# A change to a kernel

A Trainium2 kernel in Tile. Each change is traced through the code before it is run; then its result is given, and at the end why.

## The inputs

From the reference program:

~~~python
D_MODEL = 1024
BATCH = 1
SEQ = 256
DEPTH = 2
GRID_W = 64
CTX_LEN = 256
HEAD_DIM = 64
N_MIXERS = 4
GROUP_W = D_MODEL // N_MIXERS
MIX_W = N_MIXERS * GROUP_W
A_HEADS = GROUP_W // HEAD_DIM
A_KV_HEADS = A_HEADS // 2
WINDOW = 128
WIN_BLOCK = 128
B_HEADS = GROUP_W // HEAD_DIM
NB_ROWS = 8
NB_COLS = 16
NB_KEY_COLS = 2 * NB_COLS
CONV_W = 3
D_HEADS = GROUP_W // HEAD_DIM
SCAN_CHUNK = 64
LB_FLOOR = 1e-20
ROPE_THETA = 10000.0
AXIS_DIM = HEAD_DIM // 2
PEER_HEADS = 8
PEER_NKEYS = 128
PEER_EXPERTS = PEER_NKEYS * PEER_NKEYS
PEER_DQ = D_MODEL // 4
PEER_TOPK = 16
PEER_TOKEN_BLOCK = 128
N_MOD = 6
EPS = 1e-6
MASK_VALUE = -1e30
SPLIT_SIZES = (A_HEADS * HEAD_DIM, A_KV_HEADS * HEAD_DIM, A_KV_HEADS * HEAD_DIM,
               B_HEADS * HEAD_DIM, B_HEADS * HEAD_DIM, B_HEADS * HEAD_DIM,
               GROUP_W, GROUP_W, GROUP_W,
               GROUP_W, GROUP_W, GROUP_W, GROUP_W, GROUP_W)
IN_W = sum(SPLIT_SIZES)
_drawn_inputs = setup_inputs
def setup_inputs(seed: int = 0) -> dict:
    key = jax.random.key(seed)
    ks = jax.random.split(key, 21)
    nrm = lambda k, shape, s: jax.random.normal(k, shape, jnp.float32) * s
    return {
        'x': nrm(ks[0], (BATCH, SEQ, D_MODEL), 1.0),
        'c': nrm(ks[1], (BATCH, D_MODEL), 1.0),
        'ctx': nrm(ks[2], (BATCH, CTX_LEN, D_MODEL), 1.0),
        'c_ctx': nrm(ks[3], (D_MODEL,), 1.0),
        'w_mod': nrm(ks[4], (DEPTH, D_MODEL, N_MOD * D_MODEL), 0.5 * D_MODEL ** -0.5),
        'b_mod': nrm(ks[5], (DEPTH, N_MOD * D_MODEL), 0.02),
        'norm_mix': 1.0 + nrm(ks[6], (DEPTH, D_MODEL), 0.02),
        'norm_ffn': 1.0 + nrm(ks[7], (DEPTH, D_MODEL), 0.02),
        'w_in': nrm(ks[8], (DEPTH, D_MODEL, IN_W), D_MODEL ** -0.5),
        'conv_w': nrm(ks[9], (DEPTH, CONV_W, GROUP_W), CONV_W ** -0.5),
        'attn_sink': nrm(ks[10], (DEPTH, A_HEADS), 0.5),
        'na_rpb': nrm(ks[11], (DEPTH, B_HEADS, 2 * NB_ROWS - 1, 2 * NB_COLS - 1), 0.1),
        'lb_logits': nrm(ks[12], (DEPTH, GROUP_W), 0.5),
        'group_norm': 1.0 + nrm(ks[13], (DEPTH, MIX_W), 0.02),
        'w_out': nrm(ks[14], (DEPTH, MIX_W, D_MODEL), MIX_W ** -0.5),
        'peer_wq': nrm(ks[15], (DEPTH, D_MODEL, PEER_HEADS * PEER_DQ), D_MODEL ** -0.5),
        'peer_k1': nrm(ks[16], (DEPTH, PEER_NKEYS, PEER_DQ // 2), (PEER_DQ // 2) ** -0.5),
        'peer_k2': nrm(ks[17], (DEPTH, PEER_NKEYS, PEER_DQ // 2), (PEER_DQ // 2) ** -0.5),
        'peer_u': nrm(ks[18], (DEPTH, PEER_EXPERTS, D_MODEL), D_MODEL ** -0.5),
        'peer_v': nrm(ks[19], (DEPTH, PEER_EXPERTS, D_MODEL), PEER_HEADS ** -0.5),
        'final_norm': 1.0 + nrm(ks[20], (D_MODEL,), 0.02),
    }
def setup_inputs(seed=0):
    import zlib
    import numpy as np
    out = dict(_drawn_inputs(seed))
    spreads = {}
    factors = {'norm_mix': 4.002,
     'norm_ffn': 4.656,
     'attn_sink': 8.0,
     'na_rpb': 8.0,
     'group_norm': 4.936,
     'final_norm': 2.962}
    for name, (base, spread) in spreads.items():
        noise = np.random.default_rng([zlib.crc32(name.encode()), seed]).standard_normal(out[name].shape)
        drawn = base * np.exp(spread * noise) if base else spread * noise
        out[name] = jnp.asarray(drawn.astype(out[name].dtype))
    for name, factor in factors.items():
        out[name] = (out[name] * factor).astype(out[name].dtype)
    return out
~~~

## The kernel

This version passes the check below. Parts that the changes do not touch are left out, as marked.

~~~python
import math
from contextlib import ExitStack
import numpy as np
import concourse.bass as bass
import concourse.tile as tile
from concourse import mybir
F32 = mybir.dt.float32
F32R = mybir.dt.float32r
BF16 = mybir.dt.bfloat16
I32 = mybir.dt.int32
U32 = mybir.dt.uint32
U8 = mybir.dt.uint8
AF = mybir.ActivationFunctionType
ALU = mybir.AluOpType
AX = mybir.AxisListType
PSUM = bass.MemoryType.PSUM
DRAM = bass.MemoryType.DRAM
P = 128
D = 1024
KT = 8
C = 256
T = 512
DEPTH = 2
EPS = 1e-6
NEG = -1e30
LOG_FLOOR = math.log(1e-20)
NE = 128
NHEAD = 8
TOPK = 16
SIZES = (256, 128, 128, 256, 256, 256, 256, 256, 256, 256, 256, 256, 256, 256)
NAMES = ("aq", "ak", "av", "bq", "bk", "bv", "cx", "cb", "cc", "dq", "zf", "zb", "di", "dg")
SLABS = ("dq", "zf", "zb", "di", "aq", "akv", "bq", "bk", "bv", "cx", "cc", "cb", "dg")
WIDE = ("di", "bv", "dg")
LEVELS = (64, 32, 16, 8, 4, 2, 1)
REGIONS = ((0, 1, 16), (1, 2, 8), (2, 4, 5), (4, 8, 3), (8, 16, 1))
NCAND = sum((a1 - a0) * nb for a0, a1, nb in REGIONS)
SMALL = ([("cT", (KT, 2))]
         + [(f"{n}{l}", s) for l in range(DEPTH)
            for n, s in (("b_mod", (6, KT)), ("norm_mix", (KT,)), ("norm_ffn", (KT,)), ("group_norm", (KT,)),
                         ("conv_w", (2, 3)), ("sink", (4,)))]
         + [("fin", (KT,)), ("lb", (2, 2)), ("ident", (P,)), ("ones", (P,)), ("iota", (P,))])
FIRST = np.r_[0:D, D + 768:2 * D]
TABLES = "natural_log_exp_and_others"
ORDERS = (('d_z:0', 'd_z:1', 'd_q', 'd_in', 'consts', 'a_proj', 'd_level:0', 'd_level:5', 'd_level:4', 'd_level:2', 'd_level:1', 'd_level:3', 'd_level:6', 'd_states:0', 'd_level:7', 'a_attn:3', 'd_states:1', 'a_attn:0', 'b_q', 'd_out', 'a_attn:2', 'b_v', 'b_k', 'b_attn:3', 'a_attn:1', 'd_gate', 'b_attn:2', 'b_attn:0', 'd_norm', 'b_attn:1', 'c_x', 'c_c', 'a_norm', 'b_norm', 'c_b'), ('consts', 'd_z:0', 'd_in', 'd_z:1', 'd_q', 'a_proj', 'd_level:0', 'd_level:3', 'd_states:0', 'd_level:1', 'd_level:7', 'a_attn:2', 'd_level:4', 'a_attn:3', 'd_level:5', 'd_level:2', 'd_states:1', 'd_level:6', 'd_out', 'b_k', 'd_gate', 'b_v', 'b_q', 'b_attn:2', 'a_norm', 'b_attn:3', 'c_x', 'c_c', 'c_b', 'd_norm', 'b_norm'))
HIGH = ('ssvsssssssssvsssvsssvssssv', 'vvvvvvsvvvsssvvsvsvvsssssv')
LOW = ('vvvgvvgvgvgvvvgvvvgggvvggv', 'gvgvvvgvgvgvgggvvggvgvvggg')
FIRST_SLABS = (("zf", 0), ("zf", 1), ("zb", 0))
NSP0 = 36
HELD = (0, 2, 4, 6)
NROW = 5
LOOK = 4
SPQ = (1.0, 1.0)
SPG = (0.5, 4.0)
LKT = 2
LKV = 1
SPX = ((0, 2), (0, 0))
LOWQ = ('g', 'g')
LOWU = ('g', 'g')
LOWV = (("vv", "gg"), ("vv", "vv"))
GATED = (1, 4)
VALUES = (5, 0)
USTAGE = 0
MANUAL = {getattr(mybir.EngineType, e) for e in ("DVE", "Pool", "Activation", "PE")}
POOLS = "v"
PLAN = ((1, 0, 0, 0, 1, 0, 0, 4), (0, 0, 0, 0, 0, 1, 0, 1))
EARLY = (16,)
LATER = (0,)
EARLYB = 3
MANG = None
MODS0 = 60
NSP1 = 88
MODS1 = (5,)
TICK1 = (8, 4, 3)
ND = 3
SPLITG = ('f', 's')
def _columns():
    start = dict(zip(NAMES, np.cumsum((0,) + SIZES[:-1]).tolist()))
    cols = {n: np.arange(start[n], start[n] + s) for n, s in zip(NAMES, SIZES)}
    heads = cols["aq"].reshape(4, 64)
    cols["aq"] = heads[[0, 2, 1, 3]].reshape(-1)
    cols["akv"] = np.concatenate([cols["ak"], cols["av"]])
    return np.concatenate([cols[n] for n in SLABS])
def _constants():
    out = {}
    t = np.arange(C)
    inv = np.float32(10000.0) ** (-np.arange(0, 32, 2, dtype=np.float32) / np.float32(32))
# ... lines 87 to 102 left out
    i = np.arange(P)[None, :]
    lm = np.zeros((P, len(LEVELS) + 1, P), np.int32)
    for n, s in enumerate(LEVELS):
        lm[:, n] = (j // (2 * s) == i // (2 * s)) & ((j // s) != (i // s))
    lm[:, -1] = i == j
# ... lines 108 to 112 left out
def _rpb_index():
    qc = np.arange(64)
    win0 = np.clip(qc - 8, 0, 48)
    kc = np.arange(64)
    ok = (kc[None, :] >= win0[:, None]) & (kc[None, :] < win0[:, None] + 16)
    dcol = np.clip(kc[None, :] - qc[:, None], -15, 15) + 15
    r = np.arange(4)
    drow = r[None, :] - r[:, None] + 7
    return drow, dcol, ok
def _layout(inp):
    a = {}
    f = lambda v: np.ascontiguousarray(v)
    xT = np.concatenate([inp["ctx"][0], inp["x"][0]], 0).T
    a["xT"] = f(xT.reshape(KT, P, T).transpose(1, 0, 2))
    cT = np.stack([inp["c_ctx"], inp["c"][0]], -1)
    small = {"cT": cT.reshape(KT, P, 2).transpose(1, 0, 2)}
# ... lines 129 to 139 left out
    small["lb"] = inp["lb_logits"].reshape(DEPTH, 2, P).transpose(2, 1, 0)
    small["ident"] = np.eye(P, dtype=np.float32)
    small["ones"] = np.ones((P, P), np.float32)
    small["iota"] = np.tile(np.arange(P, dtype=np.float32), (P, 1))
    assert [(n, x.shape[1:]) for n, x in small.items()] == list(SMALL)
    a["small"] = f(np.concatenate([x.reshape(P, -1) for x in small.values()], 1))
    w = inp["w_in"][:, :, _columns()]
# ... lines 147 to 163 left out
class Kernel:
    def __init__(self, tc, A, out, dbg=None):
        self.tc, self.nc, self.A, self.out = tc, tc.nc, A, out
        self.dbg = dbg or (lambda *a: None)
        self.n = 0
        self.nsplit = 0
        self.nslab = 0
        self.nmm = 3
        self.shared = {}
    def nm(self, s):
        self.n += 1
        return f"{s}_{self.n}"
    def t(self, pool, shape, dt=F32, tag=None, bufs=None):
        pool, bufs = self.shared.get(tag, (pool, bufs))
        kw = {} if bufs is None else {"bufs": bufs}
        return pool.tile(shape, dt, tag=tag, name=self.nm(tag), **kw)
    def split(self, pool, w, tag, bufs, low="gpsimd", high="scalar"):
        nc = self.nc
        h = self.t(pool, list(w.shape), F32R, tag + "H", bufs)
        lo = self.t(pool, list(w.shape), F32R, tag + "L", bufs)
        if high == "scalar":
            nc.scalar.activation(h, w, AF.Copy)
        else:
            nc.vector.tensor_copy(h, w)
        e = nc.gpsimd if low == "gpsimd" else nc.vector
        e.tensor_tensor(lo, w, h.bitcast(F32), op=ALU.subtract)
        return h, lo
    def mm3(self, ps, lhs, rhs, start=True, stop=True, skip=False):
        nc = self.nc
        n = len(lhs)
        seq = [(lhs[k][m], rhs[k][0]) for k in range(n) for m in range(2)] + [(lhs[k][0], rhs[k][1]) for k in range(n)]
        for m, (x, y) in enumerate(seq):
            nc.tensor.matmul(ps, x, y, start=start and m == 0, stop=stop and m == len(seq) - 1, skip_group_check=skip)
# ... lines 197 to 207 left out
        self.ident, self.ones, self.iota = (self.small[n] for n in ("ident", "ones", "iota"))
# ... lines 209 to 215 left out
    def mixer_consts(self, pool):
        nc, A = self.nc, self.A
        m = self.t(pool, [P, len(LEVELS) + 1, P], I32, tag="big")
        nc.sync.dma_start(m, A["lmask"])
        self.lmask = self.t(pool, [P, len(LEVELS) + 1, P], U8, tag="lmask")
        nc.gpsimd.tensor_copy(self.lmask, m)
        self.cos = self.t(pool, [P, C], tag="cos")
        nc.sync.dma_start(self.cos, A["cos"])
        self.sin = self.t(pool, [P, C], tag="sin")
        nc.sync.dma_start(self.sin, A["sin"])
    def silu_c(self, pool):
        nc = self.nc
        c = self.small["cT"]
        a = self.t(pool, [P, KT, 2], tag="cv1")
        l1 = self.t(pool, [P, KT, 2], tag="cv2")
        self.sc = self.t(pool, [P, KT, 2], tag="silu_c")
        self.sigmoid(a, l1, c)
        nc.vector.tensor_tensor(self.sc, c, a, op=ALU.mult)
    def sigmoid(self, out, tmp, z, tmp2=None):
        nc = self.nc
        nc.scalar.activation(tmp, z, AF.Abs)
        nc.scalar.activation(tmp, tmp, AF.Exp, scale=-1.0)
        nc.scalar.activation(tmp, tmp, AF.Ln, bias=self.one)
        nc.vector.scalar_tensor_tensor(out, z, 0.0, tmp, op0=ALU.min, op1=ALU.subtract)
        nc.scalar.activation(out, out, AF.Exp)
    def silu_rows(self, pool, pspool, tag):
        nc = self.nc
        rows = self.t(pool, [P, 2, D], tag="silu_rows", bufs=1)
        for v in range(2):
            for h in range(2):
                ps = self.t(pspool, [P, 4, P], tag=tag)
                for k in range(4):
                    nc.tensor.matmul(ps[:, k, :], self.sc[:, h * 4 + k, v:v + 1].to_broadcast([P, P]), self.ident,
                                     start=True, stop=True)
                nc.scalar.activation(rows[:, v, h * 512:h * 512 + 512], ps.rearrange("p k n -> p (k n)"), AF.Copy)
        return rows
    def mod_rows(self, l, m, d, modt, rows, pool=None, tag="wraw", bufs=None, streams=(0, 1), junk=None):
        nc = self.nc
        w = self.t(pool, [P, KT, P], tag=tag, bufs=bufs).rearrange("p k n -> p (k n)")
        nc.sync.dma_start(w, self.A["w_modT"][l, m, d])
        for v in streams:
            j = self.t(junk, [P, T], tag="modj" if junk else "t2").bitcast(BF16)
            nc.vector.tensor_tensor_reduce(j, w, rows[:, v, :], 1.0, self.bmod[l][:, m, d:d + 1],
                                           op0=ALU.mult, op1=ALU.add, accum_out=modt[m][d // 4][:, d % 4, v:v + 1])
    def mod_first(self, c0, n, m, d0, modt, pool, pspool):
        nc = self.nc
        ws = []
# ... lines 263 to 268 left out
        ps = self.t(pspool, [2, 512], tag="mm")
# ... lines 270 to 276 left out
        nc.vector.tensor_tensor(modt[m][d0 // 4][:, d0 % 4:d0 % 4 + nd], pt[:, :nd], b, op=ALU.add)
    def fold_norm(self, modt, m, h, norm, v=0):
        x = modt[m][h][:, :, v:]
        self.nc.vector.scalar_tensor_tensor(x, x, 1.0, norm[:, h * 4:h * 4 + 4].unsqueeze(2).to_broadcast(list(x.shape)),
                                            op0=ALU.add, op1=ALU.mult)
    def rstd_from(self, out, ps, n, eng=None):
        nc = self.nc
        nc.scalar.activation(out, ps, AF.Ln, scale=1.0 / n, bias=self.eps)
        nc.scalar.activation(out, out, AF.Exp, scale=-0.5)
    def norm_start(self):
        self.sqsum = self.t(None, [P, T], tag="t2")
        self.rstd = self.t(None, [P, T], tag="rstd")
    def sumsq(self, k, c, psp, tag, eng=None):
        nc = self.nc
        if k == 0:
            nc.scalar.activation(self.sqsum[:, c], self.xT[:, k, c], AF.Square)
            return
        sq = self.t(None, [P, T], tag="t2")
        nc.scalar.activation(sq[:, c], self.xT[:, k, c], AF.Square)
        if k < KT - 1:
            (eng or nc.vector).tensor_tensor(self.sqsum[:, c], self.sqsum[:, c], sq[:, c], op=ALU.add)
        else:
            ps = self.t(psp, [P, T], tag=tag)
            nc.tensor.matmul(ps[:, c], self.ones, self.sqsum[:, c], start=True, stop=False)
            nc.tensor.matmul(ps[:, c], self.ones, sq[:, c], start=False, stop=True)
            self.rstd_from(self.rstd[:, c], ps[:, c], D)
    def norm_mod(self, lo, modt, msc, msh, wp):
        nc = self.nc
        H = self.t(None, [P, KT, T], F32R, tag="hH")
        L = self.t(None, [P, KT, T], F32R, tag="hL")
# ... lines 307 to 316 left out
        return H, L
    def halves(self, lo):
        return [(s, slice(max(lo, s * C), s * C + C)) for s in (1, 0) if lo < s * C + C]
    def resid(self, d, src, gate, s, c, off=0):
        x = src[:, c.start - off:c.stop - off]
        self.nc.vector.scalar_tensor_tensor(self.xT[:, d, c], x, gate[d // 4][:, d % 4, s:s + 1],
                                            self.xT[:, d, c], op0=ALU.mult, op1=ALU.add)
    def in_slab(self, l, name, ct):
        e = {"s": "scalar", "v": "vector", "g": "gpsimd"}
        n = self.nslab
        self.nslab += 1
        return self.w_slab(self.A["w_in"][l, SLABS.index(name) * 2 + ct], e[HIGH[l][n % len(HIGH[l])]],
                           (e[LOW[l][n % len(LOW[l])]],))
    def w_slab(self, src, high="vector", low=("gpsimd", "vector")):
        nc = self.nc
        w = self.t(None, [P, KT, P], tag="wraw")
        nc.sync.dma_start(w, src)
        self.nsplit += 1
        return self.split(None, w, "w", None, low=low[self.nsplit % len(low)], high=high)
    def proj(self, w, hx, lo, psp, cut=False):
        ps = self.t(psp, [P, T], tag="mm", bufs=self.nmm)
        for c in ([c for _, c in self.halves(lo)] if cut else [slice(lo, T)]):
            self.mm3(ps[:, c], [(w[0][:, k, :], w[1][:, k, :]) for k in range(KT)],
                     [(hx[0][:, k, c], hx[1][:, k, c]) for k in range(KT)])
        return ps
    def hgrn_lb(self, pool):
        nc = self.nc
        V = nc.vector
# ... lines 345 to 347 left out
        V.tensor_tensor(lg, lg, mx.unsqueeze(2).to_broadcast([P, 2, 2]), op=ALU.subtract)
# ... lines 349 to 354 left out
        V.tensor_tensor(lg, lg, ls.unsqueeze(2).to_broadcast([P, 2, 2]), op=ALU.subtract)
# ... lines 356 to 361 left out
        V.tensor_tensor(amc, a, c, op=ALU.subtract)
# ... lines 363 to 367 left out
    def gates(self, l, z, ct, k_out, G_out, rev, pool):
        nc = self.nc
        V, S = nc.vector, nc.scalar
# ... lines 371 to 373 left out
        S.activation(a, a, AF.Exp, scale=-1.0)
        S.activation(a, a, AF.Ln, bias=self.one)
        V.scalar_tensor_tensor(ls, z, 0.0, a, op0=ALU.min, op1=ALU.subtract)
        u = self.t(pool, [P, T], tag="t2")
        V.tensor_tensor(u, ls, z, op=ALU.subtract)
# ... lines 379 to 387 left out
        V.scalar_tensor_tensor(a, ls, amc, mx, op0=ALU.min, op1=ALU.subtract)
        S.activation(a, a, AF.Exp)
        S.activation(a, a, AF.Ln, bias=self.one)
        V.tensor_tensor(a, a, mx, op=ALU.add)
# ... lines 392 to 399 left out
        V, S, Gp = nc.vector, nc.scalar, nc.gpsimd
# ... lines 401 to 439 left out
    def hgrn_level(self, n, at, l, q, k, G, pool, psp):
        nc = self.nc
        V, S, Gp = nc.vector, nc.scalar, nc.gpsimd
# ... lines 443 to 445 left out
        KB = self.t(pool, [P, 2, T], tag="big")
        QB = self.t(pool, [P, 2, T], tag="big")
        if s == 0:
            Gp.tensor_tensor(KB[:, :, lo:], k[0][:, :, lo:], k[1][:, :, lo:], op=ALU.add)
            Q = q
        else:
# ... lines 452 to 469 left out
            Q = QB
        for t0 in range(lo // P, 4, 2):
# ... lines 472 to 478 left out
            for hh in range(2):
# ... lines 480 to 483 left out
                else:
                    V.copy_predicated(dst, self.lmask[:, n].unsqueeze(1).to_broadcast([P, 4, P]), src)
    def hgrn_out(self, at, di, dirs, psp):
        nc = self.nc
        def o(tt, hh):
# ... lines 489 to 501 left out
    def attention(self, name, l, qT, kx, kc, v, heads, tt, y, pool, psp, mask=None, sink=None):
        nc = self.nc
        V, S = nc.vector, nc.scalar
# ... lines 505 to 539 left out
        for h, (qi, ki, half, vc) in enumerate(heads):
# ... lines 541 to 543 left out
            PT = self.t(pool, [P, 4, P], tag="PT", bufs=2)
# ... lines 545 to 549 left out
    def group_norm(self, y, tts, pool):
        nc = self.nc
        lo = tts[0]
        ss = self.t(pool, [P, 4], tag="ss", bufs=2)
        for tt in tts:
            j = self.t(pool, [P, 256], tag="junk", bufs=1)
            nc.scalar.activation(j, y[:, tt, :], AF.Square, accum_out=ss[:, tt:tt + 1])
        rstd = self.t(pool, [P, 4], tag="rg", bufs=2)
        self.rstd_from(rstd[:, lo:], ss[:, lo:], 256)
        for tt in tts:
            nc.vector.tensor_scalar(y[:, tt, :], y[:, tt, :], rstd[:, tt:tt + 1], None, op0=ALU.mult)
    def y_split(self, l, k, src, lo, yT):
        gn = self.gn[l][:, k:k + 1]
        self.nc.scalar.activation(yT[0][:, k, lo:], src, AF.Copy, scale=gn)
        self.nc.vector.scalar_tensor_tensor(yT[1][:, k, lo:], src, gn, yT[0][:, k, lo:].bitcast(F32),
                                            op0=ALU.mult, op1=ALU.subtract)
    def group_out(self, l, g, y, tts, yT, psp):
        for ct in range(2):
            pt = self.t(psp, [P, T], tag="tr")
            for tt in tts:
                self.nc.tensor.transpose(pt[:, tt * P:(tt + 1) * P], y[:, tt, ct * P:(ct + 1) * P], self.ident)
            self.y_split(l, g * 2 + ct, pt[:, tts[0] * P:], tts[0] * P, yT)
    def mixers(self, l, modt, tick=None, pre=()):
        nc, A, tc = self.nc, self.A, self.tc
        V, S, Gp = nc.vector, nc.scalar, nc.gpsimd
        last = l == DEPTH - 1
        lo = C if last else 0
        tts = list(range(lo // P, 4))
        with ExitStack() as es:
            fp = es.enter_context(tc.tile_pool(name=f"fp{l}", bufs=1))
            psp = es.enter_context(tc.tile_pool(name=f"ps{l}", bufs=2, space=PSUM))
            hx = self.norm_mod(0, modt, 1, 0, fp)
            slabs = list(pre)
            def feat(name, ct, lo):
                w = slabs.pop(0) if slabs else self.in_slab(l, name, ct)
                b.nfeat += 1
                ps = self.proj(w, hx, lo, psp, last and b.nfeat <= 3)
                if tick:
                    ticks(1)
                return ps
            def rows(name, dst, scale=1.0, lo=0):
                for ct in range(2):
                    ps = feat(name, ct, lo)
                    S.activation(dst[:, ct, lo:], ps[:, lo:], AF.Copy, scale=scale)
# ... lines 594 to 607 left out
            def ticks(n):
                b.nslab += n
                tick(b.nslab)
            def tokens(ps, lo, out):
                x = self.t(fp, [P, T], tag="t2")
                S.activation(x[:, lo:], ps[:, lo:], AF.Copy)
                pt = self.t(psp, [P, 4, P], tag="tr")
                for tt in range(lo // P, 4):
                    nc.tensor.transpose(pt[:, tt, :], x[:, tt * P:(tt + 1) * P], self.ident)
                if out is not None:
                    V.tensor_copy(out, pt)
                return pt
# ... lines 620 to 622 left out
            def d_q():
                b.q = self.t(fp, [P, 2, T], tag="dq")
                rows("dq", b.q, lo=lo)
            def d_z(d):
                if d == 0:
                    self.cmask = self.t(fp, [P, T], tag="cmask")
                    nc.sync.dma_start(self.cmask, A["cmask"])
                kk = self.t(fp, [P, 2, T], tag=f"dk{d}")
                gg = self.t(fp, [P, 2, T], tag=f"dG{d}")
                for ct in range(2):
                    self.gates(l, feat(("zf", "zb")[d], ct, 0), ct, kk[:, ct, :], gg[:, ct, :], d == 1, fp)
                b.kd[d], b.Gd[d] = kk, gg
            def consts():
                self.mixer_consts(fp)
            def d_states(d):
                b.states[d] = self.hgrn_states(l, d, b.q, b.kd[d], b.Gd[d], b.di, fp, psp, fp)
            def d_in():
                b.di = self.t(fp, [P, 4, 256], tag="di")
                for n, ps in enumerate(wide("di", 0)):
                    S.activation(b.di[:, n * 2:n * 2 + 2], ps, AF.Copy)
            def d_level(n):
                if n == 0:
                    b.at = self.t(fp, [P, 2, 4, 2, P], tag="attnT")
                self.hgrn_level(n, b.at, l, b.q, b.kd, b.Gd, fp, psp)
            def d_out():
                of = self.hgrn_out(b.at, b.di, [b.states[0], b.states[1]], psp)
                b.yd = self.t(fp, [P, 4, 256], tag="yd")
                for tt in tts:
                    yv = b.yd[:, tt, :].rearrange("p (c h d) -> p h c d", c=2, h=2)
                    for hh in range(2):
                        V.tensor_copy(yv[:, hh], of(tt, hh))
            def d_gate():
                for n, ps in enumerate(wide("dg", lo)):
                    sg, tmp = [self.t(fp, [P, T], tag="t2").rearrange("p (t c) -> p t c", c=256) for _ in range(2)]
                    self.sigmoid(sg, tmp, ps)
                    V.tensor_tensor(sg, sg, ps, op=ALU.mult)
                    y = b.yd[:, lo // P + n * 2:lo // P + n * 2 + 2]
                    V.tensor_tensor(y, y, sg, op=ALU.mult)
            def d_norm():
                self.group_norm(b.yd, tts, fp)
# ... lines 663 to 676 left out
            def a_attn(tt):
                if not hasattr(b, "ya"):
                    b.ya = self.t(fp, [P, 4, 256], tag="ya")
                if tt >= 2:
                    amask = self.t(fp, [P, 2, T], tag="big")[:, 0, :]
                    nc.sync.dma_start(amask, A["amask"][:, tt - 2, :])
                heads = [(0, 0, 0, 0), (1, 0, 0, 0), (0, 0, 1, 64), (1, 0, 1, 64)]
                self.attention("a", l, b.aq, lambda ki: b.ak[:, ki, :], lambda ki: b.ak[:, ki, :C], b.av, heads, tt, b.ya,
                               fp, psp, mask=lambda h: amask, sink=self.sink[l])
            def a_norm():
                self.group_norm(b.ya, tts, fp)
            def b_q():
                b.bq = self.t(fp, [P, 2, T], tag="dk0")
                rows("bq", b.bq, 0.125, lo)
            def b_k():
                b.bk = self.t(fp, [P, 2, T], tag="dk1")
                rows("bk", b.bk)
            def b_v():
                b.bv = self.t(fp, [P, 4, 256], tag="dG0")
                for n, ps in enumerate(wide("bv", 0)):
                    S.activation(b.bv[:, n * 2:n * 2 + 2], ps, AF.Copy)
# ... lines 698 to 710 left out
            def b_norm():
                self.group_norm(b.yb, tts, fp)
            def c_x():
                b.u = self.t(fp, [P, 2, T], tag="big")
                rows("cx", b.u, lo=lo)
# ... lines 716 to 767 left out
    def top16(self, v, i, s, s2):
        V = self.nc.vector
        V.max(v[:, 0:8], s)
        V.max_index(i[:, 0:8], v[:, 0:8], s)
        V.match_replace(s2, v[:, 0:8], s, -3.0e38)
        V.max(v[:, 8:16], s2)
        V.max_index(i[:, 8:16], v[:, 8:16], s2)
    def chosen(self, tts, v, i, ts, eid, pool):
        nc = self.nc
        V, Gp = nc.vector, nc.gpsimd
# ... lines 778 to 808 left out
    def gates_of(self, ts, pool, after):
        V = self.nc.vector
        shape = list(ts.shape)
        te = self.t(pool, shape, tag="te", bufs=1)
        V.tensor_tensor(te, ts, ts[:, :, :, 0:1].to_broadcast(shape), op=ALU.subtract)
        with self.tc.issue_after(after):
            self.nc.scalar.activation(ts, te, AF.Exp)
        sm = self.t(pool, shape[:3], tag="gsum", bufs=1)
        V.tensor_reduce(sm, ts, axis=AX.X, op=ALU.add)
        V.reciprocal(sm, sm)
        V.tensor_tensor(ts, ts, sm.unsqueeze(3).to_broadcast(shape), op=ALU.mult)
    def slots(self, xs, pool, psp):
        pt = self.t(psp, [P, 4, P], tag="G")
        for n, x in enumerate(xs):
            self.nc.tensor.transpose(pt[:, n, :], x.rearrange("p h k -> p (h k)"), self.ident)
        sl = self.t(pool, [P, 3, P], tag="slots", bufs=3)
        self.nc.scalar.activation(sl, pt[:, :3], AF.Copy)
        return sl
    def split_gates(self, sl, pool):
        gh = self.t(pool, [P, P], F32R, tag="gH", bufs=1)
        self.nc.scalar.activation(gh, sl[:, 2], AF.Copy)
        g = self.t(pool, [P, 2, P], tag="gHL", bufs=2)
        self.nc.scalar.activation(g[:, 0], gh.bitcast(F32), AF.Copy)
        self.nc.vector.tensor_tensor(g[:, 1], sl[:, 2], g[:, 0], op=ALU.subtract)
        return g
    def gathered(self, l, gate, h2, idx, gates, gp, mods, modt):
        nc = self.nc
        V, S, Gp = nc.vector, nc.scalar, nc.gpsimd
        N = NHEAD * TOPK
# ... lines 838 to 843 left out
        def fetch():
            if todo:
                n, k = todo.pop()
                x = self.t(gp, [P, D], tag="row", bufs=NROW)
                if n == "m":
                    nc.sync.dma_start(x, self.A["w_modT"][k])
                else:
                    Gp.indirect_dma_start(out=x, out_offset=None, in_=rows[n],
                                          in_offset=bass.IndirectOffsetOnAxis(ap=idx[:, k:k + 1], axis=0))
                ring.append((n, k, x))
# ... lines 854 to 862 left out
        for _ in range(LOOK):
            fetch()
        yield
        acc = accp = None
# ... lines 867 to 912 left out
    def peer(self, l, mods, todo=()):
        nc, A, tc = self.nc, self.A, self.tc
        V, S, Gp = nc.vector, nc.scalar, nc.gpsimd
        last = l == DEPTH - 1
        modt = mods[l]
        lo = C if last else 0
        dl = C if last else P
# ... lines 920 to 923 left out
        with ExitStack() as es:
            cp = es.enter_context(tc.tile_pool(name=f"pc{l}", bufs=1))
            dp = es.enter_context(tc.tile_pool(name=f"pd{l}", bufs=1, space=DRAM))
            psp = es.enter_context(tc.tile_pool(name=f"pp{l}", bufs=2, space=PSUM))
# ... lines 928 to 930 left out
            def low(s):
                return tuple({"g": "gpsimd", "v": "vector"}[x] for x in s)
            def u_load(i, spilling=False):
                return [self.w_slab(A["uT"][l, i + e], "scalar", low(LOWU[l] if spilling else "g")) for e in range(2)]
            def u_pair(ws):
                ga = self.t(cp, [P, 2, n], tag="ga", bufs=3)
                for e, (wh, wl) in enumerate(ws):
                    ps = self.t(psp, [P, n], tag="S")
                    self.mm3(ps, [(wh[:, k, :], wl[:, k, :]) for k in range(KT)],
                             [(h2[0][:, k, dl:], h2[1][:, k, dl:]) for k in range(KT)])
                    self.gelu = S.activation(ga[:, e, :], ps, AF.Gelu_apprx_tanh)
                return ga
            def spill(upto):
                while self.spilled < min(upto, nsp):
                    i = self.spilled
                    self.spilled += 2
                    nc.sync.dma_start(sp_d[i:i + 2].rearrange("i j t -> j i t"), u_pair(u_load(i, True)))
            self.spilled = 0
            self.later = []
            with ExitStack() as e1:
                sp = e1.enter_context(tc.tile_pool(name=f"psm{l}", bufs=1))
                pgp = e1.enter_context(tc.tile_pool(name=f"pgp{l}", bufs=2, space=PSUM))
# ... lines 953 to 955 left out
                with tc.tile_pool(name=f"pq{l}", bufs=2) as qp:
# ... lines 957 to 984 left out
                    self.gates_of(ts[:, c], sp, self.gelu.ins)
                    if not last:
                        idx = self.t(cp, [P, NHEAD * TOPK], I32, tag="idx")
                        V.tensor_copy(idx, eid[:, 0].rearrange("p h k -> p (h k)"))
# ... lines 989 to 991 left out
                    jf = self.t(sp, [P, 4, NHEAD, TOPK], tag="jf")
                    c = slice(dts[0], 4)
                    V.tensor_copy(ei[:, c], eid[:, c])
                    V.tensor_scalar(ei[:, c], ei[:, c], 127, None, op0=ALU.bitwise_and)
                    V.tensor_copy(jf[:, c], ei[:, c])
                    Gp.tensor_tensor(eid[:, c], eid[:, c], jf[:, c], op=ALU.subtract)
                if not last:
                    work = self.gathered(l, modt[5], h2, idx, gates, cp, todo, mods)
                    self.gps, self.early = (pgp, "G"), True
                base += 2 * SPX[l][1]
                spill(base)
                with tc.tile_pool(name=f"pg{l}", bufs=1) as gp, (tc.manual_schedule(engines={getattr(mybir.EngineType, e) for e in MANG}) if MANG else ExitStack()):
                    sls = [self.slots((jf[:, tt], eid[:, tt], ts[:, tt]), gp, pgp) for tt in dts]
                    gs = [self.split_gates(sl, gp) for sl in sls] if "s" in SPLITG[l] else None
                    for n_tt, (tt, sl) in enumerate(zip(dts, sls)):
                        for b in range(4):
                            st = self.t(gp, [P, NE, 32], tag="gst", bufs=2)
                            for t0 in range(0, 32, 4):
                                x = b * 32 + t0
                                fast = SPLITG[l][x // 4 % len(SPLITG[l])] == "s"
                                xdt = F32R if fast else F32
                                X = self.t(gp, [P, 4, P], xdt, tag="X" if fast else "Xf", bufs=3)
                                if fast:
                                    pg = self.t(pgp, [P, 4, 2, P], tag="G2")
                                    Y = self.t(gp, [P, 4, 2, P], F32R, tag="Y", bufs=3)
# ... lines 1017 to 1021 left out
                                else:
                                    pg = self.t(pgp, [P, 4, P], tag="G")
                                    Y = self.t(gp, [P, 4, P], tag="Yf", bufs=3)
# ... lines 1025 to 1030 left out
                                if fast:
                                    for t in range(4):
                                        nc.tensor.matmul(pg[:, t].rearrange("p e i -> p (e i)"), X[:, t, :],
                                                         Y[:, t].rearrange("p e i -> p (e i)"), start=True, stop=True)
                                    gl = self.t(gp, [P, 4, P], tag="gl", bufs=2)
                                    S.activation(gl, pg[:, :, 1], AF.Copy)
                                    V.tensor_tensor(st[:, :, t0:t0 + 4], pg[:, :, 0].rearrange("p t i -> p i t"),
                                                    gl.rearrange("p t i -> p i t"), op=ALU.add)
                                else:
                                    for t in range(4):
                                        nc.tensor.matmul(pg[:, t, :], Y[:, t, :], X[:, t, :], start=True, stop=True)
                                    copy = S.activation(st[:, :, t0:t0 + 4], pg.rearrange("p t i -> p i t"), AF.Copy)
                                if t0 in LATER and not last:
                                    with tc.issue_after(copy.ins):
                                        for f in self.later:
                                            f()
                                    self.later = []
                                if t0 in EARLY and not last and (tt - dts[0]) * 4 + b >= EARLYB:
                                    next(work)
                            nc.sync.dma_start(Gd[:, (tt - dts[0]) * 4 + b], st)
                            spill(base + int(((tt - dts[0]) * 4 + b + 1) * SPG[l]) * 2)
                    spill(nsp)
            with ExitStack() as e2:
                vp = e2.enter_context(tc.tile_pool(name=f"pv{l}", bufs=2))
                pvp = e2.enter_context(tc.tile_pool(name=f"pvp{l}", bufs=2, space=PSUM))
                if last:
                    pacc = [self.t(pvp, [P, 2, C], tag=f"pa{b}", bufs=1) for b in range(4)]
                else:
                    held = {d: self.t(pvp, [P, T], tag=f"pa{d}", bufs=1) for d in HELD}
                    loose = [d for d in range(KT) if d not in held]
                    acc = {d: self.t(vp, [P, n], tag=f"acc{d}", bufs=1) for d in loose}
                    self.rows1 = self.silu_rows(vp, pvp, "V")
                    nc.sync.dma_start(self.rows_d, self.rows1[:, 1:])
                    self.gps, self.early = (pvp, "V"), False
                    for f in self.later:
                        f()
                order = list(range(nsp, NE, 2)) + list(range(0, nsp, 2))
                def u_stage(g):
                    if g >= len(order):
                        return
                    i = order[g]
                    if i >= nsp:
                        b.u[g] = u_load(i)
                    else:
                        b.ga[g] = self.t(cp, [P, 2, n], tag="ga", bufs=3)
                        nc.sync.dma_start(b.ga[g], sp_d[i:i + 2].rearrange("i j t -> j i t"))
                def score(g):
                    if g in b.u:
                        b.ga[g] = u_pair(b.u.pop(g))
                        b.gelu = self.gelu
                def v_load(g):
                    i = order[g]
                    if g % 2 == 0:
                        b.gt = self.t(vp, [P, n // 32, 4, 32], tag="gt")
                        nc.sync.dma_start(b.gt, Gd[:, :, i:i + 4, :])
                    b.w = [self.t(None, [P, KT, P], tag="wraw").rearrange("p k n -> p (k n)") for e in range(2)]
                    for e in range(2):
                        nc.sync.dma_start(b.w[e], A["v"][l, i + e])
                def gated(g):
                    ga = b.ga.pop(g)
                    gv = ga.rearrange("p e (b t) -> p e b t", t=32)
                    V.tensor_tensor(gv, gv, b.gt[:, :, g % 2 * 2:g % 2 * 2 + 2].rearrange("p b e t -> p e b t"), op=ALU.mult)
                    b.ah = self.t(vp, [P, 2, n], F32R, tag="ah")
                    b.al = self.t(vp, [P, 2, n], F32R, tag="al")
                    S.activation(b.ah, ga, AF.Copy)
                    b.gated = ga
                def gated_low(g):
                    V.tensor_tensor(b.al, b.gated, b.ah.bitcast(F32), op=ALU.subtract)
                def values(g):
                    b.vs = [self.split(vp, w, "v", 4, low={"v": "vector", "g": "gpsimd"}[LOWV[l][order[g] < nsp][e]])
                            for e, w in enumerate(b.w)]
                b = _Bag()
                b.u, b.ga = {}, {}
                last_u = max(g for g, i in enumerate(order) if i >= nsp)
                u_stage(0)
                v_load(0)
                score(0)
                u_stage(1)
                gated(0)
                gated_low(0)
                values(0)
                dcs = [slice(d * P, d * P + P) for d in range(KT)]
                local = lambda c: slice(c.start - dl, c.stop - dl)
                if not last:
                    e2.enter_context(tc.manual_schedule(engines=MANUAL))
                for g, i in enumerate(order):
                    ah, al, vs = b.ah, b.al, b.vs
                    left = len(order) - 1 - g
                    if left:
                        v_load(g + 1)
                        score(g + 1)
                        if g + 1 == last_u:
                            if last:
                                with tc.issue_after(b.gelu.ins):
                                    S.preload_act_table_set(TABLES)
                            else:
                                S.preload_act_table_set(TABLES)
                    def ahead(d):
                        if not left:
                            return
                        if d == GATED[0]:
                            gated(g + 1)
                        if d == GATED[1]:
                            gated_low(g + 1)
                        if d == USTAGE:
                            u_stage(g + 2)
                        if d == (VALUES[order[g + 1] < nsp]):
                            values(g + 1)
                    def mm(ps, d, c, **kw):
                        self.mm3(ps, [(vs[e][0][:, dcs[d]], vs[e][1][:, dcs[d]]) for e in range(2)],
                                 [(ah[:, e, c], al[:, e, c]) for e in range(2)], **kw)
                    if last:
                        if left == 0:
                            self.norm_start()
                        for d in range(KT):
                            mm(pacc[d // 2][:, d % 2, :], d, slice(0, n), start=g == 0 and d % 2 == 0, stop=left == 0,
                               skip=True)
                            ahead(d)
                            if left == 0:
                                V.scalar_tensor_tensor(self.xT[:, d, C:], pacc[d // 2][:, d % 2, :],
                                                       modt[5][d // 4][:, d % 4, 1:2], self.xT[:, d, C:],
                                                       op0=ALU.mult, op1=ALU.add)
                                self.sumsq(d, slice(C, T), psp, "S")
                    elif left:
                        for d in range(KT):
                            if d in held:
                                mm(held[d][:, dl:], d, slice(0, n), start=g == 0, stop=False, skip=True)
                            else:
                                ps = self.t(pvp, [P, T], tag="V")
                                mm(ps[:, dl:], d, slice(0, n))
                                if left < ND:
                                    for s, c in self.halves(dl):
                                        self.resid(d, ps, modt[5], s, c)
                                elif g == 0:
                                    V.tensor_copy(acc[d], ps[:, dl:])
                                else:
                                    V.tensor_tensor(acc[d], acc[d], ps[:, dl:], op=ALU.add)
                                if left == ND:
                                    for s, c in self.halves(dl):
                                        self.resid(d, acc[d], modt[5], s, c, dl)
                            ahead(d)
                            for _ in range(PLAN[g + 2 > last_u][d]):
                                next(work, None)
                    else:
                        for _ in work:
                            pass
                        self.norm_start()
                        for s, c in self.halves(dl):
                            for d in range(KT):
                                ps = held[d] if d in held else self.t(pvp, [P, T], tag="V")
                                mm(ps[:, c], d, local(c), start=d not in held, skip=d in held)
                                self.resid(d, ps, modt[5], s, c)
                                self.sumsq(d, slice(s * C, s * C + C), psp, "S")
    def run(self, stop=None):
        nc, A, tc = self.nc, self.A, self.tc
        V, S = nc.vector, nc.scalar
        with ExitStack() as es:
            cp = es.enter_context(tc.tile_pool(name="cp", bufs=1))
            S.preload_act_table_set(TABLES)
            for tag, bufs in (("wraw", 4), ("wH", 3), ("wL", 3), ("hH", 1), ("hL", 1), ("t2", 4), ("rstd", 1)):
                self.shared[tag] = (cp, bufs)
            self.consts(cp)
            self.xT = self.t(cp, [P, KT, T], tag="xT")
            self.silu_c(cp)
            fin = self.small["fin"]
# ... lines 1196 to 1198 left out
            with tc.tile_pool(name="sr", bufs=1) as srp:
                self.shared["big"] = (srp, 6)
                with tc.tile_pool(name="wm", bufs=1) as wm, tc.tile_pool(name="wmp", bufs=2, space=PSUM) as wmp:
                    rows = self.silu_rows(srp, wmp, "mm")
                    self.norm_start()
                    for h in range(2):
                        ks = slice(h * 4, h * 4 + 4)
                        nc.sync.dma_start(self.xT[:, ks], A["xT"][:, ks])
                        for k in range(h * 4, h * 4 + 4):
                            self.sumsq(k, slice(0, T), wmp, "mm", nc.gpsimd)
                    for h in range(2):
                        if h:
# ... lines 1211 to 1215 left out
                        self.fold_norm(mods[0], 1, h, self.nmix[0])
                        if not h:
                            self.mod_first(0, 512, 0, 0, mods[0], wm, wmp)
                            pre = [self.in_slab(0, n, ct) for n, ct in FIRST_SLABS]
                rest = [(m, d) for m in (2, 3, 4) for d in range(KT)]
                def tick(done):
                    while len(rest) > max(0, 24 - 4 * max(0, done - 8) // 3):
                        m, d = rest.pop(0)
                        self.mod_rows(0, m, d, mods[0], rows)
                        if m == 4 and d % 4 == 3:
                            self.fold_norm(mods[0], 4, d // 4, self.nffn[0])
                self.mixers(0, mods[0], tick, pre)
            dp = es.enter_context(tc.tile_pool(name="rd", bufs=1, space=DRAM))
            self.rows_d = self.t(dp, [P, 1, D], tag="rows_d")
            self.dbg("xT1_0", self.xT)
            if stop == "mix0":
                return
            todo = [(0, 5, d) for d in range(KT)] + [(1, m, d) for m in range(6) if m not in MODS1 for d in range(KT)]
            self.peer(0, mods, todo)
            self.dbg("xT2_0", self.xT)
            if stop == "peer0":
                return
            self.hgrn_lb(cp)
            with tc.tile_pool(name="big1", bufs=6) as bp:
                self.shared["big"] = (bp, 6)
                rows = self.t(bp, [P, 1, D], tag="rows1", bufs=1)
                nc.sync.dma_start(rows, self.rows_d)
                rest1 = [(m, d) for m in MODS1 for d in range(KT)]
                total = len(rest1)
                def tick1(done):
                    while len(rest1) > max(0, total - TICK1[1] * max(0, done - TICK1[0]) // TICK1[2]):
                        m, d = rest1.pop(0)
                        w = self.t(None, [P, KT, P], tag="wraw").rearrange("p k n -> p (k n)")
                        nc.sync.dma_start(w, A["w_modT"][1, m, d])
                        j = self.t(None, [P, T], tag="t2").bitcast(BF16)
                        V.tensor_tensor_reduce(j, w, rows[:, 0, :], 1.0, self.bmod[1][:, m, d:d + 1], op0=ALU.mult,
                                               op1=ALU.add, accum_out=mods[1][m][d // 4][:, d % 4, 1:2])
                        if m == 4 and d % 4 == 3:
                            self.fold_norm(mods[1], 4, d // 4, self.nffn[1], 1)
                self.mixers(1, mods[1], tick1)
# ... lines 1256 to 1258 left out
            with tc.tile_pool(name="fn", bufs=4) as fp:
# ... lines 1260 to 1267 left out
class _Alias:
    def __init__(self, pool, **names):
        self.pool, self.names = pool, names
    def tile(self, shape, dt, tag=None, **kw):
        kw.pop("bufs", None)
        return self.pool.tile(shape, dt, tag=self.names.get(tag, tag), **kw)
def kernel(**inputs):
# ... lines 1275 to 1279 left out
    A = {}
    feeds = {}
    for name, a in arrays.items():
        feeds[f"in_{name}_dram"] = a
        A[name] = nc.dram_tensor(f"in_{name}_dram", a.shape, mybir.dt.from_np(a.dtype), kind="ExternalInput").ap()
    out = nc.dram_tensor("out_0_dram", (P, KT, C), F32, kind="ExternalOutput").ap()
# ... lines 1286 to 1291 left out
~~~

## The check

Each version is built for the chip and then run in the instruction-level simulator with its race detector on. The run must end, and the outputs must be finite and agree with the reference within bounds. A version can fail by a data race, a semaphore race, a deadlock, NaN or inf, wrong values, a read of memory that it has not written, or a refusal by the build. The simulator fills memory that was never written with NaN and refuses most reads of bytes that still belong to an earlier tile. Tile gives a tile its slot at its first write; tiles of one tag take their slots in the order in which the code first writes them, while other ready work may be reordered; a deadlock over slots is found when the kernel is built. The race detector takes semaphore waits and drains, with what follows from them, as order. Queue order serves between TensorE's matmuls and transposes, except in the row-tile case below; on another engine it does not order a compute instruction's write after an earlier compute instruction's read, whatever the distance. It also counts as data races, when nothing orders them, two engines on one PSUM bank and 32-partition quadrant, reads included; two matmuls from different row tiles of one tiling mode into one bank and quadrant; and two Pool instructions in which different Q7 cores both read or both write the same 16 partitions, the cores being counted from each operand's start partition. A wait on an engine's compute instruction covers its earlier compute instructions. Most reads of SBUF or PSUM bytes last written under another tensor's name are refused, padding included.

## Change 1, to the kernel above

~~~diff
--- before.py
+++ after.py
@@ -46,7 +46,6 @@
 LOW = ('vvvgvvgvgvgvvvgvvvgggvvggv', 'gvgvvvgvgvgvgggvvggvgvvggg')
 FIRST_SLABS = (("zf", 0), ("zf", 1), ("zb", 0))
 NSP0 = 36
-HELD = (0, 2, 4, 6)
 NROW = 5
 LOOK = 4
 SPQ = (1.0, 1.0)
@@ -71,7 +70,6 @@
 NSP1 = 88
 MODS1 = (5,)
 TICK1 = (8, 4, 3)
-ND = 3
 SPLITG = ('f', 's')
 def _columns():
     start = dict(zip(NAMES, np.cumsum((0,) + SIZES[:-1]).tolist()))
@@ -1053,15 +1051,13 @@
             with ExitStack() as e2:
                 vp = e2.enter_context(tc.tile_pool(name=f"pv{l}", bufs=2))
                 pvp = e2.enter_context(tc.tile_pool(name=f"pvp{l}", bufs=2, space=PSUM))
-                if last:
-                    pacc = [self.t(pvp, [P, 2, C], tag=f"pa{b}", bufs=1) for b in range(4)]
-                else:
-                    held = {d: self.t(pvp, [P, T], tag=f"pa{d}", bufs=1) for d in HELD}
-                    loose = [d for d in range(KT) if d not in held]
-                    acc = {d: self.t(vp, [P, n], tag=f"acc{d}", bufs=1) for d in loose}
-                    self.rows1 = self.silu_rows(vp, pvp, "V")
+                taus = list(range(n // P))
+                taus = taus[-2:] + taus[:-2]
+                pacc = {(tau, h): self.t(pvp, [P, 512], tag=f"pa{tau}{h}", bufs=1) for tau in taus for h in range(2)}
+                if not last:
+                    self.rows1 = self.silu_rows(vp, psp, "S")
                     nc.sync.dma_start(self.rows_d, self.rows1[:, 1:])
-                    self.gps, self.early = (pvp, "V"), False
+                    self.gps, self.early = (psp, "S"), False
                     for f in self.later:
                         f()
                 order = list(range(nsp, NE, 2)) + list(range(0, nsp, 2))
@@ -1109,8 +1105,6 @@
                 gated(0)
                 gated_low(0)
                 values(0)
-                dcs = [slice(d * P, d * P + P) for d in range(KT)]
-                local = lambda c: slice(c.start - dl, c.stop - dl)
                 if not last:
                     e2.enter_context(tc.manual_schedule(engines=MANUAL))
                 for g, i in enumerate(order):
@@ -1136,51 +1130,40 @@
                             u_stage(g + 2)
                         if d == (VALUES[order[g + 1] < nsp]):
                             values(g + 1)
-                    def mm(ps, d, c, **kw):
-                        self.mm3(ps, [(vs[e][0][:, dcs[d]], vs[e][1][:, dcs[d]]) for e in range(2)],
-                                 [(ah[:, e, c], al[:, e, c]) for e in range(2)], **kw)
-                    if last:
-                        if left == 0:
-                            self.norm_start()
-                        for d in range(KT):
-                            mm(pacc[d // 2][:, d % 2, :], d, slice(0, n), start=g == 0 and d % 2 == 0, stop=left == 0,
-                               skip=True)
-                            ahead(d)
-                            if left == 0:
-                                V.scalar_tensor_tensor(self.xT[:, d, C:], pacc[d // 2][:, d % 2, :],
-                                                       modt[5][d // 4][:, d % 4, 1:2], self.xT[:, d, C:],
-                                                       op0=ALU.mult, op1=ALU.add)
-                                self.sumsq(d, slice(C, T), psp, "S")
-                    elif left:
-                        for d in range(KT):
-                            if d in held:
-                                mm(held[d][:, dl:], d, slice(0, n), start=g == 0, stop=False, skip=True)
-                            else:
-                                ps = self.t(pvp, [P, T], tag="V")
-                                mm(ps[:, dl:], d, slice(0, n))
-                                if left < ND:
-                                    for s, c in self.halves(dl):
-                                        self.resid(d, ps, modt[5], s, c)
-                                elif g == 0:
-                                    V.tensor_copy(acc[d], ps[:, dl:])
-                                else:
-                                    V.tensor_tensor(acc[d], acc[d], ps[:, dl:], op=ALU.add)
-                                if left == ND:
-                                    for s, c in self.halves(dl):
-                                        self.resid(d, acc[d], modt[5], s, c, dl)
-                            ahead(d)
+                    seq = [(tau, h, e, m) for tau in taus for e in range(2) for m in range(3) for h in range(2)]
+                    for x, (tau, h, e, m) in enumerate(seq):
+                        nc.tensor.matmul(pacc[tau, h], (ah, ah, al)[m][:, e, tau * P:(tau + 1) * P],
+                                         vs[e][m == 1][:, h * 512:h * 512 + 512], start=g == 0 and e == m == 0,
+                                         stop=left == 0 and e == 1 and m == 2, skip_group_check=True)
+                        d = (x + 1) * KT // len(seq) - 1
+                        if d == x * KT // len(seq) - 1:
+                            continue
+                        ahead(d)
+                        if not last and left:
                             for _ in range(PLAN[g + 2 > last_u][d]):
                                 next(work, None)
-                    else:
-                        for _ in work:
-                            pass
-                        self.norm_start()
-                        for s, c in self.halves(dl):
-                            for d in range(KT):
-                                ps = held[d] if d in held else self.t(pvp, [P, T], tag="V")
-                                mm(ps[:, c], d, local(c), start=d not in held, skip=d in held)
-                                self.resid(d, ps, modt[5], s, c)
-                                self.sumsq(d, slice(s * C, s * C + C), psp, "S")
+                if not last:
+                    for _ in work:
+                        pass
+                self.norm_start()
+                f = {}
+                for tau in taus:
+                    f[tau] = self.t(vp, [P, D], tag="vH", bufs=4)
+                    for h in range(2):
+                        dst = f[tau].bitcast(F32)[:, h * 512:h * 512 + 512]
+                        if h:
+                            V.tensor_copy(dst, pacc[tau, h])
+                        else:
+                            S.activation(dst, pacc[tau, h], AF.Copy)
+                for s, c in self.halves(dl):
+                    for d in range(KT):
+                        ps = self.t(psp, [P, T], tag="S")
+                        for tau in sorted(taus):
+                            at = dl + tau * P
+                            if c.start <= at < c.stop:
+                                nc.tensor.transpose(ps[:, at:at + P], f[tau][:, d * P:(d + 1) * P], self.ident)
+                        self.resid(d, ps, modt[5], s, c)
+                        self.sumsq(d, c, psp, "S")
     def run(self, stop=None):
         nc, A, tc = self.nc, self.A, self.tc
         V, S = nc.vector, nc.scalar
~~~

### Trace

1. Hunks in order.
 - `HELD` and `ND` go.
 - Second-phase PSUM: the `pa{b}` tiles (layer 1), and the `held`, `acc` and `V` tiles (layer 0), become `pacc[tau, h]`, each `[P, 512]` with its own tag. `silu_rows` and `self.gps` move from `(pvp, "V")` to `(psp, "S")`.
 - `dcs` and `local` go.
 - The value matmuls swap operands: `ah`/`al` are stationary, `vs` moving, output token-major.
 - New ending: `pacc` is copied into `f[tau]` (tag `vH`), transposed through `psp` tag `S`, then `resid` and `sumsq`.

2. Removed names. Printed uses of `HELD`, `ND`, `dcs`, `local`, `held`, `acc`, `loose` and `mm` in `peer` all lie in removed lines. The `acc` in `gathered` is its own local. The name `f` is a loop variable over `self.later` before it becomes a dict; no printed closure in `peer` reads it. Nothing dangles in the printed code.

3. PSUM space. Layer 0: `dl` = 128, and the old slices `ps[:, dl:]` holding `n` columns give n = 384, so there are three taus, ordered [1, 2, 0]. `pacc` takes 6 tags × 1 buffer × 2 KiB = 6 banks. `psp` tag `S` has 2. Total 8. The old layout was 4 held + 2 `V` + the same `psp`, also 8, so any unseen tag of `psp` would already have overflowed. Layer 1: n = 256, two taus, 4 banks, as the old `pacc`. The Trainium skill's PSUM page gives eight 2 KiB banks per partition, so it fits exactly.

4. Shapes under tag `S`: `u_pair` uses 384 columns (1536 B), `silu_rows` uses `[P, 4, P]` (2048 B), `sumsq` uses `[P, T]` (2048 B). Each is one padded bank. The tile which `gathered` requests through `self.gps` is in left-out lines; it already had to work in tags `G` and `V`, both one bank by their printed tiles.

5. Does tag `S` now deadlock? Before the loop, `silu_rows` writes four tiles in turn, each freed by its ScalarE copy. Then `self.later` runs, then `score(0)`. Within the loop, `u_pair` takes two tiles, each freed by the `Gelu_apprx_tanh` right after its matmuls in code order. Under `manual_schedule`, PE's second `u_pair` tile waits only on earlier ScalarE work. If the generator kept one tile over a yield (lines left out), one slot would still circulate. Nothing printed closes a cycle.

6. Matmul meaning. `vs[e]` is `(vH, vL)`, each `[P, 1024]` with expert j on partitions; `ah[:, e, ...]` also has j on partitions. The product `lhsT.T @ rhs` gives token × feature. For m = 0, 1, 2 the pairs are `ah·vH`, `ah·vL` and `al·vH`: `(ah, ah, al)[m]` and `vs[e][m == 1]`. These are the same three terms as `mm3`. Stationary width is 128, moving width 512, output 2 KiB in one bank; both operands are F32R. Legal.

7. Start bits. `start=g == 0 and e == m == 0` chains as e == 0 and m == 0, so each `(tau, h)` gets one start, its first matmul at g = 0. Could a start clear another group's bits? The PSUM page says a first matmul clears the whole bank on its quadrants; every group has its own bank. Interleaving h = 0 and h = 1 is therefore safe. Stop falls at the last g with e = 1, m = 2.

8. The callback index. Layer 0: `len(seq)` = 36. x = 0: 8 // 36 - 1 = -1 and the previous is -1, so skip. x = 4: 40 // 36 - 1 = 0 against 32 // 36 - 1 = -1, so d = 0. x = 17: 144 // 36 - 1 = 3 against 2. x = 35: 7 against 6. Each of d = 0..7 occurs once. Layer 1: 24 matmuls, d advances every third, last at x = 23. So `u_stage`, `gated`, `gated_low`, `values` and `PLAN` all still fire, in the old order.

9. Operand lifetime. `ah, al, vs` are captured before `gated(g + 1)` replaces `b.ah`. `ah` has two buffers: g and g + 1 occupy both, and g - 1 was freed by matmuls earlier on PE. `vH`/`vL` with four slots hold two generations of two. For spilled pairs `values(g + 1)` comes at d = 0, still writing g - 1's slots, whose matmuls precede. The `wraw` order is unchanged.

10. `f[tau]` in tag `vH`: `[P, D]` F32, 4096 B, the same as the F32R tiles there. Three tiles in layer 0, two in layer 1, four slots. The last generation's slots are freed by the last matmuls, on which no `f` reader is a prerequisite. Each half of `f` is written, h = 0 by ScalarE and h = 1 by VectorE, covering columns 0..1023 before any transpose. The PSUM banks read by the two are different. The `bitcast(F32)` of an F32 tile changes nothing.

11. Transposes. Layer 0, s = 1, c = 256..511: tau 1 at 256, tau 2 at 384. s = 0, c = 128..255: tau 0 at 128. Layer 1: tau 0 at 256, tau 1 at 384. `resid` with `off=0` reads `ps[:, c]`, exactly the columns just written; no unwritten columns are read. Output is feature d on partitions, tokens on columns, matching `xT[:, d, c]`. Input and `ident` are F32, as in `group_out`.

12. Is `modt[5]` ready? The todo list has (0, 5, d), produced through `work`; it is drained before the first `resid`. The old early `resid` is gone, so the dependency is only looser. `sumsq` at d = 0 writes `sqsum`, and at d = 7 takes one more `S` tile; the preceding `ps` tiles are freed by `resid`, issued earlier. `norm_start` precedes both halves once, and the halves use disjoint columns. Layer 1 does not touch `work`.

13. SBUF: four `acc` tiles of 1536 B disappear in layer 0 and nothing is added outside `vH`; layer 1 adds nothing. Shrinking, so no sum is needed.

14. Weighing: no printed line yields a fault. The riskiest new access is the moved `self.gps` in the `S` tag beside `u_pair`, closed by the immediate gelu release and one-bank shapes; next is `f` in `vH`, closed by four slots and full writes. Numerics keep the same terms in fp32 accumulation. The remaining doubt lies in the left-out generator lines. The forecast is a pass.

Verdict before the run: it passes the check (chance of passing: 87 in 100).

### Result

The version read memory that it had not written, or went out of bounds.

~~~text
RuntimeError: Attempt to read data for sbuf tensor rstd_2908_15409 (id: 2457) accessed memory that's potentially conflicting with
  - rstd_588_2705 (line 177, 
~~~

## Trying a fix

The message, cut after `line 177`, says that a read of tile `rstd_2908_15409` met bytes still held by `rstd_588_2705`; 177 is the failing version's `return pool.tile` in `t`. Tag `rstd` has one buffer, so both tiles share a slot. In layer 0, `halves(dl)` with `dl` = 128 yields columns 256..511 and 128..255. The change's `self.sumsq(d, c, psp, "S")` therefore writes only columns 128..511 of the new `rstd`. Next, `mixers(1, ...)` calls `norm_mod(0, ...)`, whose left-out body likely reads `rstd` from column 0. The removed call passed `slice(s * C, s * C + C)`, covering 0..511. A repair must write columns 0..127 from the unchanged `xT`. Restoring that slice in `sumsq` suffices; `resid` and the transposes must keep `c`, as no PEER output exists below 128.

~~~diff
--- before.py
+++ after.py
@@ -1164,5 +1164,5 @@
                                 nc.tensor.transpose(ps[:, at:at + P], f[tau][:, d * P:(d + 1) * P], self.ident)
                         self.resid(d, ps, modt[5], s, c)
-                        self.sumsq(d, c, psp, "S")
+                        self.sumsq(d, slice(s * C, s * C + C), psp, "S")
     def run(self, stop=None):
         nc, A, tc = self.nc, self.A, self.tc
~~~

With s = 0 the sums, the ones matmuls and `rstd` now cover columns 0..255, and with s = 1 columns 256..511, so the whole tile is written before layer 1. Layer 1's own ending is unchanged, since its half is already 256..511. No tile or bank is added; `xT` columns 0..127 are already written. A later fault hidden by this read remains possible, mainly in layer 1's token-major ending, but its slots and columns agree. A pass is likely. Chance of passing: 92 in 100.

The patched version passed the check.

The run confirms that the full half-slice in `sumsq` ends the refused read and that no later fault follows; the patched version was not run on a chip. The patch cures the fault and gives up no part of the change. That `norm_mod` is the reader remains a guess at left-out lines. "the transposes must keep `c`" is false: `c.start <= at < c.stop` picks the same blocks for 0..255. `resid` does need the cut slice, because the loop writes nothing to `ps` below 128. The try's "unchanged `xT`" and "no PEER output exists below 128" are not shown: `gathered` takes `modt[5]` and an `idx` copied from `eid[:, 0]`, the first 128 tokens, so its left-out lines probably add the output of those tokens to `xT`.

## Why change 1 failed

The rule, that most reads of bytes last written under another tensor's name are refused, comes from the check, and the message shows such a refusal. Before the change, `sumsq` in layer 0 took each whole half, so every column of the new tile was written although this loop's residual skipped the first 128 tokens.

A chip would probably be harmed by the same code (not run): for context tokens 0..127 the slot would still hold the factors of an earlier norm. They are wrong if `gathered` has changed those tokens since, which its arguments suggest but its left-out lines do not show.

The trace in hindsight. Step 12 is the failure. It says "the halves use disjoint columns" and never asks whether they also cover every column. Step 1 listed `sumsq` at the end but not that its argument changed from `slice(s * C, s * C + C)` to `c`.

Step 11 had already worked out 128..255 for s = 0 and used it only for `resid` and the transposes, where it does no harm. Setting that range beside the likely next consumer, `norm_mod(0, ...)` in `mixers`, and `("rstd", 1)` in the shared tags would have shown the gap.

Step 14's "no printed line yields a fault" falls with it. Step 1 also files `acc` under PSUM, a harmless slip: `vp` holds it in SBUF, as step 13 counts it.

To carry over. When a rewritten loop keeps a call but passes a narrower slice, compare the union of columns it now writes with what the next reader of that tile takes; here the loop's residual may skip the first 128 tokens, but the norm for the next layer may not.
